# A change to a kernel

A Trainium2 kernel in raw Bass. Each change is traced through the code before it is run; then its result is given, and at the end why.

## The inputs

From the reference program:

~~~python
D_MODEL = 1024
BATCH = 1
SEQ = 256
DEPTH = 1
N_META = 16
BLOCK = 128
PAD_FRONT = BLOCK - N_META
N_HEADS = 8
QK_NOPE = 64
QK_ROPE = 32
V_DIM = 64
Q_LORA = 256
KV_LORA = 128
ROPE_THETA = 10000.0
ATTN_SCALE = (QK_NOPE + QK_ROPE) ** -0.5
ATTN_WIDTH = N_HEADS * V_DIM
CONV_DIM = 512
CONV_GROUPS = 8
CONV_W = 3
MIX_WIDTH = ATTN_WIDTH + CONV_DIM
IN_COLS = Q_LORA + KV_LORA + QK_ROPE + 3 * CONV_DIM
SPLITS = [Q_LORA, Q_LORA + KV_LORA, Q_LORA + KV_LORA + QK_ROPE,
          Q_LORA + KV_LORA + QK_ROPE + CONV_DIM, Q_LORA + KV_LORA + QK_ROPE + 2 * CONV_DIM]
N_GROUPS = 4
EXPERTS_PER_GROUP = 8
N_EXPERTS = N_GROUPS * EXPERTS_PER_GROUP
TOP_K = 2
D_FF = 256
EPS = 1e-6
NEG_INF = -1e30
CHUNK = 64
Q_BLOCK = 128
DA_HEADS = 4
DA_HEAD_DIM = 64
DA_V_DIM = 2 * DA_HEAD_DIM
DA_WIDTH = DA_HEADS * DA_V_DIM
ALIBI_MAX = 8.0
RET_HEADS = 4
RET_QK_DIM = 64
RET_V_DIM = 128
RET_WIDTH = RET_HEADS * RET_V_DIM
MIX_WIDTH_2 = DA_WIDTH + RET_WIDTH
DA_V_COLS = DA_WIDTH
def setup_inputs(seed=0):
    out = dict(first_inputs(seed))
    for name, value in second_inputs(seed + 1).items():
        if name != "x":
            out[name + "_2"] = value
    return out
def setup_inputs(seed=0):
    import zlib
    import numpy as np
    out = dict(_drawn_inputs(seed))
    spreads = {}
    factors = {'b_group_router': 3.972,
     'attn_norm_g_2': 2.908,
     'da_lambda_q2_2': 7.501,
     'da_lambda_k2_2': 5.629,
     'da_subln_g_2': 7.81,
     'ffn_norm_g_2': 3.974,
     'router_group_b_2': 8.0,
     'router_expert_b_2': 8.0,
     'final_norm_g_2': 8.045,
     'da_lambda_q1_2': 8.0}
    for name, (base, spread) in spreads.items():
        noise = np.random.default_rng([zlib.crc32(name.encode()), seed]).standard_normal(out[name].shape)
        drawn = base * np.exp(spread * noise) if base else spread * noise
        out[name] = __import__('jax').numpy.asarray(drawn.astype(out[name].dtype))
    for name, factor in factors.items():
        out[name] = (out[name] * factor).astype(out[name].dtype)
    return out
~~~

## The kernel

This version passes the check below. Parts that the changes do not touch are left out, as marked.

~~~python
from contextlib import ExitStack
import numpy as np
import concourse.bass as bass
from concourse import mybir
ALU = mybir.AluOpType
ACT = mybir.ActivationFunctionType
F32 = mybir.dt.float32
I32 = mybir.dt.int32
F32R = mybir.dt.float32r
AX = mybir.AxisListType.X
P = 128
D = 1024
KC = D // P
TOK = 256
TT = TOK // P
META = 16
COLS = META + TOK
# ... lines 18 to 20 left out
QK = NOPE + ROPE
QL, KVL = 256, 128
# ... lines 23 to 26 left out
DH = 4
# ... lines 28 to 30 left out
LN_GAMMA = [float(np.log1p(-np.exp2(-5.0 - h))) for h in range(DH)]
SLOPES = [float(np.exp2(-8.0 * (h + 1) / DH)) for h in range(DH)]
GROUPS, PER_GROUP, EXPERTS = 4, 8, 32
CAP = 64
SLOTS = 2 * TOK
PAIRS = EXPERTS // 2
MAX_ROUNDS = TOK // CAP
RING = 12
CH = 2048
def stream_of_phase_one(t):
# ... lines 41 to 47 left out
    block(w_in, ZC + CONV, ZC + 2 * CONV)
    out.append((t["w_uq"][0].rearrange("(p c) n -> p c n", c=2), (2, HEADS * QK)))
    out.append((t["w_ukv"][0].rearrange("p (c n) -> p c n", c=1), (1, HEADS * (NOPE + VD))))
    block(w_in, ZC + 2 * CONV, ZC + 3 * CONV)
# ... lines 52 to 60 stand in the diff
    w_out = t["w_out_2"][0].rearrange("(c p) n -> p c n", p=P)
    out = []
    for b in range(6):
        for k in range(0, KC, 4):
            out.append((w_in[:, k:k + 4, 512 * b:512 * b + 512], (4, 512)))
# ... lines 66 to 83 left out
def two_block_kernel(nc, t, out):
    ctx = ExitStack()
    with ctx:
# ... lines 87 to 108 left out
        def ev(name):
            name = SHARED[name][0] if name in SHARED else name
            if name not in events:
                events[name] = ctx.enter_context(nc.semaphore(name))
            return events[name]
        def nth(name, n):
            if (name, n) in LAST_CHUNK:
                return chunk_used, LAST_CHUNK[name, n]
            return ev(name), (SHARED[name][1] if name in SHARED else 0) + n
        ring = sb("ring", [P, RING, CH])
        h = sb("h", [P, TT, D])
        xs = sb("xs", [P, TT, D])
        xT = sb("xT", [P, KC, COLS])
        gain_row = sb("gain_row", [P, D])
        ident = sb("ident", [P, P])
        ones = sb("ones", [P, P])
        before = sb("before", [P, P])
# ... lines 126 to 132 left out
        iota = sb("iota", [P, CAP])
# ... lines 134 to 141 left out
        ps = ctx.enter_context(nc.psum_tensor("ps", [P, 8, 512], F32))
# ... lines 143 to 162 left out
        rstd = tiny(3)
# ... lines 164 to 166 left out
        fine_root = tiny(4)
        fine_r = tiny(2, 2)
# ... lines 169 to 174 left out
        lam_a = tiny(2)
        lam_b = tiny(2)
# ... lines 177 to 203 left out
        with nc.sbuf_tensor("work", [P, 17664], F32) as work:
            pass
        UNDER = 12288
# ... lines 207 to 216 left out
        mix = a(TT, D)
# ... lines 218 to 233 left out
        from_one_i = pr.rearrange("p a b c -> p (a b c)")[:, 0:SLOTS].bitcast(I32)
        m = carve(work)
        xgP = m(KC, SLOTS + CAP)
        xg2 = m(2, KC, P)
        sil = m(512)
# ... lines 239 to 244 stand in the diff
        routed = m(TT, EXPERTS)
        mask1 = m(TT, EXPERTS)
        mask2 = m(TT, EXPERTS)
# ... lines 248 to 260 stand in the diff
        onehot = exact(TT, SLOTS)
        y_high = exact(D, start=0)
        y_low = exact(D)
        scat = exact(TT, P)
        assert UNDER + parts.shape[1] <= 17664
# ... lines 266 to 281 left out
        landed = [ctx.enter_context(nc.semaphore(f"landed{s}")) for s in range(RING)]
        chunk_used = ev("chunk_used")
        phase_one = stream_of_phase_one(t)
# ... lines 285 to 290 left out
        TURN = {"m1": 1, "m2": 2}
        EARLIER = {"m1": 0, "m2": PAIRS}
        n = len(phase_one)
        for cfg, after in zip(moes, (phase_two, [])):
# ... lines 295 to 317 left out
        def _(sp):
            def load(n0, spec, turn, per_turn):
                src, shape = spec
                n_free = n0 - RING + 1
# ... lines 322 to 327 stand in the diff
            for j, spec in enumerate(phase_one):
                load(j, spec, 0, 0)
            for cfg, rest in zip(moes, (phase_two, [])):
                tag = cfg["tag"]
                for p0, turns in LOOPS:
                    if turns == 1:
# ... lines 334 to 339 stand in the diff
                        for k in range(2):
                            specs = pair_chunks(cfg["gate"], cfg["up"], cfg["down"], cfg["ff"], i * 2 + (p0 + k))
                            for j, spec in enumerate(specs):
                                load(cfg["base"] + (p0 + k) * cfg["per"] + j, spec, i, 2 * cfg["per"])
                sp.wait_ge(ev("rounds"), TURN[tag])
                extra, earlier_x = extra_rounds(sp, tag)
                with sp.If(extra > 0):
                    with sp.Fori(0, extra) as r:
                        with sp.Fori(0, PAIRS) as q:
                            specs = pair_chunks(cfg["gate"], cfg["up"], cfg["down"], cfg["ff"], q)
                            for j, (src, shape) in enumerate(specs):
                                if j % 2 == 0:
                                    sp.wait_ge(ev(f"{tag}_x_used"), (r * PAIRS + q) * cfg["per"] + j)
                                dst = spare[j % 2][:, 0:shape[0] * shape[1]].rearrange("p (a b) -> p a b", b=shape[1])
                                sp.dma_start(dst, src).then_inc(ev(f"{tag}_x_landed{j % 2}"), 16)
                for j, spec in enumerate(rest):
                    load(cfg["next"] + j, spec, 0, 0)
            for tt in range(TT):
                sp.wait_ge(ev("result"), tt + 1)
                sp.dma_start(out[0, tt * P:(tt + 1) * P, :], xs[:, tt, :]).then_inc(ev("stored"), 16)
            sp.wait_ge(ev("stored"), 16 * TT)
# ... lines 361 to 366 left out
        def _(pool):
            def keep_where(v, op, fill, base, pattern, mult):
                return pool.affine_select(out=v, in_=v, compare_op=op, fill=fill, base=base, pattern=pattern,
                                          channel_multiplier=mult)
            pool.memset(ident[:, :], 0.0).then_inc(ev("g0"), 1)
# ... lines 372 to 375 left out
            keep_where(ident[:, :], ALU.not_equal, 1.0, 0, [[-1, P]], 1).then_inc(ev("tables_ready"), 1)
            keep_where(before[:, :], ALU.is_ge, 0.0, -1, [[1, P]], -1).then_inc(ev("tables_ready"), 1)
            keep_where(mask, ALU.is_ge, NEG, META + P, [[-1, COLS]], 1).then_inc(ev("tables_ready"), 1)
            pool.iota(iota_i[:, :], pattern=[[1, CAP]], base=0, channel_multiplier=0).then_inc(ev("tables_ready"), 1)
            pool.iota(pos_i[:, 3:4], pattern=[[1, 1]], base=0, channel_multiplier=1).then_inc(ev("tables_ready"), 1)
            pool.iota(from_one_i, pattern=[[1, SLOTS]], base=1, channel_multiplier=0).then_inc(ev("tables_ready"), 1)
# ... lines 382 to 398 left out
            def squares_sum(src, dst, waits, tag, done):
                n = 0 if tag == "conv" else 2 * CC - 2
                for c in range(CC):
# ... lines 402 to 406 left out
                    if c:
                        add = pool.tensor_tensor(dst, dst, sq[:, 2, :], ALU.add)
                        if c == CC - 1:
                            add.then_inc(ev(done), 1)
                            pool.wait_ge(*nth(done, 1))
                        else:
                            add.then_inc(ev("sq_step"), 1)
# ... lines 414 to 434 stand in the diff
                return ev(f"{cfg['tag']}_x_used"), n * cfg["per"] + j
            return chunk_used, n * cfg["per"] + (cfg["base"] + j)
        def moe_scalar(act, cfg):
            tag, ff, per = cfg["tag"], cfg["ff"], cfg["per"]
            gates = KC * ff // CH * 2
# ... lines 440 to 446 left out
            def bring(pair, buf, done):
                for e in range(2):
                    act.activation(xg2[:, buf, :, CAP * e:CAP * e + CAP], xgP[:, :, window(2 * pair + e)], ACT.Copy)\
                        .then_inc(done, 1)
            def pair(n, m, sfx="", bring_next=None):
                if bring_next is not None:
# ... lines 453 to 458 stand in the diff
                act.wait_ge(*products_done(cfg, m, per, sfx))
# ... lines 460 to 466 stand in the diff
                act.wait_ge(ev("xgP_odd"), 4 * turn + 2 * half + 2)
                act.activation(xg2[:, 0, 4 * half:4 * half + 4, CAP:2 * CAP], xgP[:, 4 * half:4 * half + 4, second],
                               ACT.Copy).then_inc(ev("xg"), 1)
# ... lines 470 to 475 stand in the diff
                    for k in range(2):
                        pair(first + p0 + k, p0 + k, "", (p0 + k + 1, (k + 1) % 2) if p0 + k + 1 < PAIRS else None)
                else:
# ... lines 479 to 481 left out
            act.wait_ge(ev("rounds"), TURN[tag])
# ... lines 483 to 490 left out
            act.wait_ge(ev("experts_summed"), earlier_x * 2 + extra * PAIRS + TURN[tag])
        def moe_vector(dve, cfg, chain):
            tag, ff, per = cfg["tag"], cfg["ff"], cfg["per"]
# ... lines 494 to 506 left out
            def take_gathered(f):
                dve.wait_ge(ev("gathered"), KC * (TURN[tag] - 1) + f + 1)
                dve.tensor_scalar(xgP[:, f, 0:SLOTS], ps[:, 4 + f % 4, :], gk[:, cfg["gains"], f:f + 1], None, ALU.mult)\
                    .then_inc(ev("xgP_even"), 1)
            def hidden(n, m, sfx=""):
                dve.wait_ge(ev(f"sil{sfx}"), n + 1)
                dve.wait_ge(*products_done(cfg, m, ups, sfx))
                dve.tensor_tensor(hs[:, 0:ff], sil[:, 0:ff], ps[:, 5, 0:ff], ALU.mult).then_inc(ev(f"h{sfx}"), 1)
# ... lines 515 to 530 left out
            def one_pair(p, n):
                build_weighted(p, n)
                hidden(n, p)
                take_scatter(n)
# ... lines 535 to 540 stand in the diff
            one_pair(0, EARLIER[tag])
            with dve.Fori(1, PAIRS) as p:
                one_pair(p, p + EARLIER[tag])
            dve.wait_ge(ev("rounds"), TURN[tag])
            extra, earlier_x = extra_rounds(dve, tag)
            with dve.If(extra > 0):
                with dve.Fori(0, extra) as r:
                    dve.wait_ge(ev("experts_summed"), r * PAIRS + (earlier_x * 2 + TURN[tag]))
# ... lines 549 to 560 left out
            dve.wait_ge(ev("experts_summed"), earlier_x * 2 + extra * PAIRS + TURN[tag])
        def moe_tensor(pe, cfg):
            tag, ff, per = cfg["tag"], cfg["ff"], cfg["per"]
            fc = ff // P
            rows_ = CH // ff
            turn_ = TURN[tag] - 1
            def gather():
                for f in range(KC):
# ... lines 569 to 575 stand in the diff
                        for tt in range(TT):
                            mm = pe.matmul(ps[:, 4 + f % 4, :], v[:, tt, f::KC].bitcast(F32R),
                                           onehot[:, tt, :].bitcast(F32R), start=(k + tt == 0), stop=(k + tt == 2))
                    mm.then_inc(ev("gathered"), 1)
            def gates_and_ups(get, used, n, odd, first=False, sfx=""):
# ... lines 581 to 583 left out
                for which in range(2):
                    for k0 in range(0, KC, rows_):
# ... lines 586 to 589 left out
                        for k in range(rows_):
                            for e in range(2):
                                slots = xg2[:, odd, k0 + k, CAP * e:CAP * e + CAP]
                                if first and e == 0:
                                    slots = xgP[:, k0 + k, 0:CAP]
                                mm = pe.matmul(ps[CAP * e:CAP * e + CAP, 4 + which, 0:ff], slots, chunks[e][:, k, :],
                                               start=(k0 + k == 0), stop=(k0 + k == KC - 1), skip_group_check=True)
                                if k == rows_ - 1:
# ... lines 598 to 603 stand in the diff
                    tr = pe.transpose(ps[:, 6, c * P:(c + 1) * P], hs[:, c:ff:fc], ident[:, :])
                tr.then_inc(ev(f"hTp{sfx}"), 1)
            def turn_weights(n, sfx=""):
                pe.wait_ge(ev(f"wonehot{sfx}"), n + 1)
                for tt in range(TT):
                    tr = pe.transpose(ps[:, 7, tt * P:(tt + 1) * P], wonehot[:, tt, :], ident[:, :])
                tr.then_inc(ev(f"scatp{sfx}"), 1)
            def down(get, used, j, n, sfx=""):
                pe.wait_ge(ev(f"hT{sfx}"), n + 1)
# ... lines 613 to 636 left out
            def two_pairs(q, q_first, turn, first):
                def getter(odd):
                    n0 = cfg["base"] + (2 * q_first + odd) * per
                    def get(j, shape):
                        views = []
                        for e in range(2):
                            slot, lap = (n0 + j + e) % RING, (n0 + j + e) // RING
                            pe.wait_ge(landed[slot], turn * (16 * (2 * per // RING)) + 16 * (lap + 1))
# ... lines 645 to 647 left out
                for odd in range(2):
                    n = q * 2 + (EARLIER[tag] + odd)
                    first_pair = first and not odd
                    if not first_pair:
# ... lines 652 to 663 stand in the diff
            two_pairs(0, 0, 0, True)
            with pe.Fori(0, PAIRS // 2 - 2) as i:
                two_pairs(i + 1, 1, i, False)
            two_pairs(PAIRS // 2 - 1, PAIRS // 2 - 1, 0, False)
# ... lines 668 to 670 left out
            pe.wait_ge(ev("rounds"), TURN[tag])
            extra, earlier_x = extra_rounds(pe, tag)
            with pe.If(extra > 0):
                with pe.Fori(0, extra) as r:
                    with pe.Fori(0, PAIRS) as q:
                        n = earlier_x * 2 + (r * PAIRS + q)
                        used = ev(f"{tag}_x_used")
                        def get(j, shape):
                            turn = r * PAIRS + q
                            for e in range(2):
                                pe.wait_ge(ev(f"{tag}_x_landed{e}"), (turn * (per // 2) + (j // 2 + 1)) * 16)
# ... lines 682 to 690 left out
        def route(dve, tag, chain):
            A = lg[:, :, 0:GROUPS]
            E = lg[:, :, GROUPS:36]
            def over(v, n):
                return v.unsqueeze(2).broadcast_to([P, TT, n])
            def first_of(values, top, hit, ids, lowest, mask_out, n):
                chain(dve.tensor_tensor(hit, values, over(top, n), ALU.is_ge))
                chain(dve.scalar_tensor_tensor(hit, hit, -64.0, ids, ALU.mult, ALU.add))
                chain(dve.tensor_reduce(lowest, hit, AX, ALU.min))
                chain(dve.tensor_tensor(mask_out, hit, over(lowest, n), ALU.is_equal))
            ids4 = iota[:, 0:GROUPS].unsqueeze(1).broadcast_to([P, TT, GROUPS])
            ids32 = iota[:, 0:EXPERTS].unsqueeze(1).broadcast_to([P, TT, EXPERTS])
            chain(dve.memset(first_slot[:, 0:1], 0.0))
            dve.wait_ge(ev("router_pe"), 3 * TURN[tag] - 1)
            chain(dve.tensor_copy(lg, ps[:, 7, 0:72].rearrange("p (t e) -> p t e", t=TT)))
            chain(dve.tensor_reduce(r_gmax, A, AX, ALU.max))
            dve.tensor_tensor(r_gd, A, over(r_gmax, GROUPS), ALU.subtract).then_inc(ev("router_diff"), 1)
            first_of(A, r_gmax, r_geq, ids4, r_gi, r_gm, GROUPS)
            chain(dve.tensor_scalar(r_pen, r_gm, 1.0, 1e30, ALU.subtract, ALU.mult))
            def grouped(v):
                return v.rearrange("p t (g e) -> p t g e", g=GROUPS)
            def per_group(v):
                return v.unsqueeze(3).broadcast_to([P, TT, GROUPS, PER_GROUP])
            chain(dve.tensor_tensor(grouped(em), grouped(E), per_group(r_gm), ALU.mult))
            chain(dve.tensor_tensor(grouped(em), grouped(em), per_group(r_pen), ALU.add))
            chain(dve.tensor_reduce(r_m1, em, AX, ALU.max))
            first_of(em, r_m1, e_t, ids32, r_i1, mask1, EXPERTS)
            chain(dve.scalar_tensor_tensor(em, mask1, -2e30, em, ALU.mult, ALU.add))
            chain(dve.tensor_reduce(r_m2, em, AX, ALU.max))
            dve.tensor_tensor(r_dd, r_m2, r_m1, ALU.subtract).then_inc(ev("router_diff"), 1)
            first_of(em, r_m2, e_t, ids32, r_i2, mask2, EXPERTS)
            dve.tensor_tensor(routed, mask1, mask2, ALU.add).then_inc(ev("routed"), 1)
        def weigh_experts(dve, tag, chain):
            def over(v, n):
                return v.unsqueeze(2).broadcast_to([P, TT, n])
            dve.wait_ge(ev("router_exp"), 2 * TURN[tag] - 1)
            chain(dve.tensor_reduce(r_gsum, r_ge, AX, ALU.add))
            chain(dve.reciprocal(r_gw, r_gsum))
            dve.wait_ge(ev("router_exp"), 2 * TURN[tag])
            chain(dve.tensor_scalar(r_e1, r_e, 1.0, None, ALU.add))
            chain(dve.reciprocal(r_w1, r_e1))
            chain(dve.tensor_tensor(r_w1, r_w1, r_gw, ALU.mult))
            chain(dve.tensor_tensor(r_w2, r_w1, r_e, ALU.mult))
            chain(dve.tensor_tensor(comb, mask1, over(r_w1, EXPERTS), ALU.mult))
            chain(dve.tensor_tensor(e_t, mask2, over(r_w2, EXPERTS), ALU.mult))
            chain(dve.tensor_tensor(comb, comb, e_t, ALU.add))
        def place(dve, tag, chain):
            dve.wait_ge(ev("router_pe"), 3 * TURN[tag])
            pos = ps[:, 7, 128:192].rearrange("p (t e) -> p t e", t=TT)
            chain(dve.tensor_tensor_scan(first_slot[:, 1:EXPERTS + 1], ones[:, 0:EXPERTS], ps[:, 7, 192:224], 0.0,
                                         ALU.mult, ALU.add))
            first = first_slot[:, 0:EXPERTS].unsqueeze(1).broadcast_to([P, TT, EXPERTS])
            chain(dve.scalar_tensor_tensor(slot_of, pos, 1.0, first, ALU.add, ALU.add))
            chain(dve.tensor_tensor(slot_of, slot_of, routed, ALU.mult))
            for tt in range(TT):
                chain(dve.max(top8[:, tt, :], slot_of[:, tt, :]))
            for tt in range(TT):
                chain(dve.tensor_scalar(onehot[:, tt, :].bitcast(F32R), from_one[:, :], top8[:, tt, 0:1], None,
                                        ALU.is_equal))
                dve.scalar_tensor_tensor(onehot[:, tt, :].bitcast(F32R), from_one[:, :], top8[:, tt, 1:2],
                                         onehot[:, tt, :], ALU.is_equal, ALU.add).then_inc(ev("onehot"), 1)
# ... lines 752 to 761 stand in the diff
            chain(dve.tensor_reduce(rnd[:, 3:4], rnd[:, 0:3], AX, ALU.add))
            dve.tensor_copy(rounds_i[:, TURN[tag] - 1:TURN[tag]], rnd[:, 3:4]).then_inc(ev("rounds"), 1)
        def route_scalar(act, tag):
            act.wait_ge(ev("router_pe"), 3 * TURN[tag] - 2)
            act.activation(lgT[0:36, :], ps[0:36, 6, 0:TOK], ACT.Identity, bias=br[:, :]).then_inc(ev("lgT"), 1)
            act.wait_ge(ev("router_diff"), 2 * TURN[tag] - 1)
            act.activation(r_ge, r_gd, ACT.Exp).then_inc(ev("router_exp"), 1)
            act.wait_ge(ev("router_diff"), 2 * TURN[tag])
            act.activation(r_e, r_dd, ACT.Exp).then_inc(ev("router_exp"), 1)
        def logits(pe, tag, tt):
            pe.wait_ge(ev("wr"), 32 * TURN[tag])
# ... lines 773 to 775 left out
            if tt:
                mm.then_inc(ev("router_pe"), 1)
        def turn_logits(pe, tag):
            pe.wait_ge(ev("lgT"), TURN[tag])
            for tt in range(TT):
                tr = pe.transpose(ps[:, 7, 36 * tt:36 * tt + 36], lgT[0:36, tt * P:(tt + 1) * P], ident[0:36, 0:36])
            tr.then_inc(ev("router_pe"), 1)
        def positions_of(pe, tag):
            pe.wait_ge(ev("routed"), TURN[tag])
            r0, r1 = routed[:, 0, :], routed[:, 1, :]
            pe.matmul(ps[:, 7, 128:160], before[:, :], r0, start=True, stop=True)
            pe.matmul(ps[:, 7, 160:192], before[:, :], r1, start=True, stop=False)
            pe.matmul(ps[:, 7, 160:192], ones[:, :], r0, start=False, stop=True)
            pe.matmul(ps[:, 7, 192:224], ones[:, :], r0, start=True, stop=False)
            pe.matmul(ps[:, 7, 192:224], ones[:, :], r1, start=False, stop=True).then_inc(ev("router_pe"), 1)
# ... lines 791 to 797 left out
        TURN_BANKS = {"n1": (2, 3, 4, 5), "n2": (4, 5, 6, 7), "n3": (5, 6, 7, 0)}
        def mean_square(act, tag, tt, src, junk, wait, parts=P):
# ... lines 800 to 805 left out
        def one_over(dve, tag, tt, chain, parts=P):
            dve.wait_ge(ev("root"), nth_row(tag, tt))
            chain(dve.reciprocal(rstd[0:parts, tt:tt + 1], root[0:parts, tt:tt + 1]))
# ... lines 809 to 827 left out
        def turn_tokens(pe, tag, tt):
            pe.wait_ge(ev("xs_ready"), STAGES_XS[tag] + tt + 1)
            for k in range(KC):
                tr = pe.transpose(ps[:, TURN_BANKS[tag][2 * tt + k // 4], k % 4 * P:(k % 4 + 1) * P], xs[:, tt, k::KC],
# ... lines 832 to 834 left out
        def take_turned(dve, tag, g, tt):
            for b in range(2 - tt):
                dve.wait_ge(ev("turned"), STAGES_TURNED[tag] + 2 * tt + b + 1)
                dve.tensor_tensor(xT[:, 4 * b:4 * b + 4, META + tt * P:META + (tt + 1) * P],
                                  ps[:, TURN_BANKS[tag][2 * tt + b], :].rearrange("p (k t) -> p k t", k=4),
                                  gk[:, g, 4 * b:4 * b + 4].unsqueeze(2).broadcast_to([P, 4, P]), ALU.mult)\
                    .then_inc(ev("xT_vector"), 1)
        def take_last_turned(act, tag, g):
            act.wait_ge(ev("turned"), STAGES_TURNED[tag] + 4)
            for k in range(4, KC):
                act.activation(xT[:, k, META + P:COLS], ps[:, TURN_BANKS[tag][3], (k - 4) * P:(k - 3) * P], ACT.Copy,
                               scale=gk[:, g, k:k + 1]).then_inc(ev("xT_scalar"), 1)
# ... lines 847 to 857 left out
        def _(act):
# ... lines 859 to 890 left out
            act.activation(kT[NOPE:QK, :, :], ps[0:ROPE, 1, 0:COLS].unsqueeze(1).broadcast_to([ROPE, HEADS, COLS]),
                           ACT.Copy).then_inc(ev("kr_ready"), 1)
# ... lines 893 to 915 left out
            for g in range(4):
# ... lines 917 to 921 left out
                act.activation(u[:, g, 0:TOK], conv[:, g, :], ACT.Copy, scale=cols[:, 16 + g:17 + g])\
                    .then_inc(ev("convG_ready"), 1)
            act.wait_ge(ev("attnT_raw"), 2)
# ... lines 925 to 930 stand in the diff
            act.wait_ge(*nth("pcp", 2))
            for tt in range(TT):
                for half in range(2):
                    act.activation(mix[:, tt, 512 * half:512 * half + 512], ps[:, 2 + 2 * tt + half, :],
                                   ACT.Copy, scale=fine_r[:, 0, tt:tt + 1]).then_inc(ev("mixc"), 1)
            for tt in range(TT):
                mean_square(act, "o1", tt, mix[:, tt, :], xs[:, tt, :], (ev("mixa"), tt + 1))
                mean_square(act, "n1", tt, h[:, tt, :], xs[:, tt, :], nth("mixed1", tt + 1))
            act.wait_ge(ev("params_in"), 144)
            act.dma_start(gain_row[:, :], t["post_ffn_norm"].broadcast_to([P, D])).then_inc(ev("gain_row"), 16)
# ... lines 941 to 956 stand in the diff
            for tt in range(TT):
                mean_square(act, "o2", tt, ps[:, 2 * tt:2 * tt + 2, :], xs[:, tt, :].rearrange("p (a b) -> p a b", a=2),
                            (ev("experts_summed"), 1))
            for tt in range(TT):
                mean_square(act, "n2", tt, h[:, tt, :], xs[:, tt, :], nth("h_two", tt + 1))
            act.wait_ge(*nth("h_two", TT))
            act.dma_start(gain_row[:, :], t["final_norm_g_2"].rearrange("(a n) -> a n", a=1).broadcast_to([P, D]))\
                .then_inc(ev("gain_row"), 16)
            take_last_turned(act, "n2", 2)
            for c in range(DH):
                act.wait_ge(*nth("kdp", c + 1))
                act.activation(kdT[:, c, :], ps[:, 4 + c, 0:TOK], ACT.Copy).then_inc(ev("kd_ready"), 1)
            for tt in range(TT):
                act.wait_ge(*nth("vdp", tt + 1))
                act.activation(vda[:, tt, :], ps[:, tt, :], ACT.Copy).then_inc(ev("vd_ready"), 1)
# ... lines 972 to 977 left out
            for c in range(4):
                act.wait_ge(*nth("rp", c + 1))
                act.activation(rT[:, c, :], ps[:, c, 0:TOK], ACT.Copy).then_inc(ev("r_ready"), 1)
            exps2(1, sd1)
            for tt in range(TT):
                act.wait_ge(*nth("vrp", tt + 1))
                act.activation(vr[:, tt, :], ps[:, 4 + tt, :], ACT.Copy).then_inc(ev("vr_ready"), 1)
# ... lines 985 to 989 left out
            for tt in range(TT):
                for kind, bank in ((0, 1 + 2 * tt), (1, 2 + 2 * tt)):
# ... lines 992 to 998 left out
                    act.activation(hroot[:, tt, 4 * kind:4 * kind + 4], hss[:, tt, 4 * kind:4 * kind + 4], ACT.Sqrt,
                                   bias=eps).then_inc(ev("hroot"), 1)
# ... lines 1001 to 1020 left out
        def _(dve):
            count = [0]
            def chain(ins):
                count[0] += 1
                ins.then_inc(ev("vector_chain"), 1)
                dve.wait_ge(ev("vector_chain"), count[0])
# ... lines 1027 to 1033 left out
                dve.tensor_scalar(xs[:, tt, :], h[:, tt, :], rstd[:, tt:tt + 1], None, ALU.mult).then_inc(ev("xs_ready"), 1)
            one_over(dve, "n0", 2, chain, META)
            dve.tensor_scalar(metan, meta, rstd[0:META, 2:3], None, ALU.mult).then_inc(ev("xs_ready"), 1)
# ... lines 1037 to 1129 left out
            for g in range(4):
# ... lines 1131 to 1141 left out
                dve.tensor_copy(pT[0:META, 1 + tt, :, :] if tt == 0 else pT[0:META, 2, :, :],
                                ps[0:META, 2:6, COLS:COLS + P]).then_inc(ev("pT_ready"), 1)
                dve.wait_ge(*nth("gbp", g + 1))
                dve.tensor_tensor(conv[:, g, :], ps[:, 0, 0:TOK], conv[:, g, :], ALU.mult).then_inc(ev("conv_ready"), 1)
                if g % 2:
# ... lines 1147 to 1173 stand in the diff
            chain(dve.tensor_copy(decay[:, 0, P:TOK], dist[:, P:TOK]))
            chain(dve.scalar_tensor_tensor(dist[:, P:TOK], decay[:, 0, P:TOK], -1.0, decay[:, 0, P:TOK], ALU.mult, ALU.max))
            chain(dve.memset(dist[0:64, P + 64:TOK], 1e33))
            for hh in range(DH):
                chain(dve.tensor_scalar(bias[:, hh, :], dist, -SLOPES[hh], None, ALU.mult))
            dve.tensor_copy(rnd[:, 0:1], eps).then_inc(ev("dist_ready"), 1)
            dve.wait_ge(*nth("lag_i_ready", 1))
            dve.tensor_copy(dist, dist_i).then_inc(ev("lag_ready"), 1)
            dve.wait_ge(ev("lams_in"), 64)
            chain(dve.tensor_tensor(lams[:, 0:2, :], lams[:, 0:2, :], lams[:, 2:4, :], ALU.mult))
# ... lines 1184 to 1195 stand in the diff
                one_over(dve, "o2", tt, chain)
                chain(dve.scalar_tensor_tensor(xs[:, tt, :].rearrange("p (a b) -> p a b", a=2), ps[:, 2 * tt:2 * tt + 2, :],
                                               rstd[:, tt:tt + 1], gain_row[:, :].rearrange("p (a b) -> p a b", a=2),
                                               ALU.mult, ALU.mult))
                dve.tensor_tensor(h[:, tt, :], h[:, tt, :], xs[:, tt, :], ALU.add).then_inc(ev("h_two"), 1)
            for tt in range(TT):
                one_over(dve, "n2", tt, chain)
                dve.tensor_scalar(xs[:, tt, :], h[:, tt, :], rstd[:, tt:tt + 1], None, ALU.mult).then_inc(ev("xs_ready"), 1)
# ... lines 1204 to 1209 left out
            for mp in range(2):
                dve.scalar_tensor_tensor(sd0[:, 4 * mp:4 * mp + 4, :], ps[:, 2 + mp, :].rearrange("p (h k) -> p h k", h=DH),
                                         DD ** -0.5, bias[:, :, P:TOK], ALU.mult, ALU.add).then_inc(ev("biased0"), 1)
# ... lines 1213 to 1215 left out
            for mp in range(2):
                dve.scalar_tensor_tensor(sd1[:, 4 * mp:4 * mp + 4, :],
                                         ps[:, 4 + 2 * mp:6 + 2 * mp, :].rearrange("p a (h k) -> p (a h) k", h=2),
                                         DD ** -0.5, bias, ALU.mult, ALU.add).then_inc(ev("biased1"), 1)
# ... lines 1220 to 1261 left out
                dve.tensor_scalar(xs[:, tt, :], h[:, tt, :], rstd[:, tt:tt + 1], None, ALU.mult).then_inc(ev("xs_ready"), 1)
# ... lines 1263 to 1275 left out
        def _(pe):
            def chunk(n, spec):
                pe.wait_ge(landed[n % RING], 16 * (n // RING + 1))
                return chunk_view(n % RING, spec[1])
# ... lines 1280 to 1310 left out
            for c in range(2):
                for tt in range(TT):
                    tr = pe.transpose(ps[:, 7, c * TOK + tt * P:c * TOK + (tt + 1) * P], zq[:, tt, c:QL:2], ident[:, :])
# ... lines 1314 to 1351 left out
            for j, bank in enumerate((5, 2, 3, 4)):
# ... lines 1353 to 1355 left out
                for hh in range(4):
                    tr = pe.transpose(ps[0:QK, bank, hh * P:(hh + 1) * P], qs[:, tt, h0 + hh, :], ident[:, :])
# ... lines 1358 to 1370 left out
            def weigh_values(g):
# ... lines 1372 to 1378 left out
                for lo, n_, bank, _ in blocks:
                    for hh in range(4):
                        dst = ps[0:n_, 2 + hh, COLS:COLS + P] if bank is None else ps[0:n_, bank, hh * P:(hh + 1) * P]
                        tr = pe.transpose(dst, pr[:, g % 2, hh, lo:lo + n_], ident[:, :])
# ... lines 1383 to 1408 left out
            def project(n, lhs, out_bank, done, total, before_tile=None):
                for tt in range(TT):
                    if before_tile:
                        before_tile(tt)
                    for j in range(total // 2):
# ... lines 1414 to 1419 left out
                        if tt:
                            mm.then_inc(chunk_used, 1)
# ... lines 1422 to 1428 left out
            pe.wait_ge(ev("attnT_raw"), 2)
# ... lines 1430 to 1433 left out
            mm.then_inc(ev("fine_ms"), 1)
            pe.wait_ge(ev("attnG_ready"), 4)
            pe.wait_ge(ev("fine_root"), 1)
            project(12, gc, lambda tt, half: [6, 7, 0, 1][2 * tt + half], ev("pap"), 4)
            pe.wait_ge(ev("mixc"), 4)
            for tt in range(TT):
                turn_tokens(pe, "n1", tt)
# ... lines 1441 to 1469 stand in the diff
                turn_tokens(pe, "n2", tt)
            turned(pe, "n2", 1)
            base2 = moes[0]["next"]
            def by_token(n, banks, done, wait=None):
                if wait:
                    pe.wait_ge(*wait)
                for tt in range(TT):
                    for j in range(2):
# ... lines 1478 to 1481 left out
                        if tt:
                            mm.then_inc(chunk_used, 1)
# ... lines 1484 to 1505 left out
            for j in range(3):
                pe.wait_ge(ev("a_ready"), 1 + (j > 0))
                pe.wait_ge(*nth("r_ready", 4))
                for hh in range(DH):
                    src = sd0[:, hh, :] if j == 0 else sd1[:, hh, (j - 1) * P:j * P]
                    tr = pe.transpose(ps[:, j, hh * P:(hh + 1) * P], src, ident[:, :])
# ... lines 1512 to 1538 left out
            def turn_heads(tt):
                if tt:
                    pe.wait_ge(*nth("gr_ready", 2))
                for kind in range(2):
# ... lines 1543 to 1545 left out
                    for c in range(DH):
                        tr = pe.transpose(ps[:, 5 + j if j < 3 else 0, c * P:(c + 1) * P], src[:, tt, c * P:(c + 1) * P],
# ... lines 1548 to 1582 left out
~~~

## The check

Each version is built for the chip and then run in the instruction-level simulator with its race detector on. The run must end, and the outputs must be finite and agree with the reference within bounds. A version can fail by a data race, a semaphore race, a deadlock, NaN or inf, wrong values, a read of memory that it has not written, or a refusal by the build. The simulator fills memory that was never written with NaN and refuses most reads of bytes that still belong to an earlier tile.

## Change 1, to the kernel above

~~~diff
--- before.py
+++ after.py
@@ -52,9 +52,6 @@
     block(w_in, ZC, ZC + CONV)
     for c in (4, 6, 0, 2):
         out.append((w_out[:, c:c + 2, :], (2, D)))
-    for name in ("w_sh_gate", "w_sh_up"):
-        out.append((t[name][0].rearrange("(p c) n -> p c n", c=KC), (KC, 256)))
-    out.append((t["w_sh_down"][0].rearrange("(p c) n -> p c n", c=2), (2, D)))
     return out
 def stream_of_phase_two(t):
     w_in = t["w_in_2"][0].rearrange("(p c) n -> p c n", c=KC)
@@ -239,6 +236,8 @@
         hs = m(512)
         hT = m(4, P)
         y = m(D)
+        bias = m(DH, TOK, start=9344)
+        decay = m(DH, TOK)
         wonehot = m(TT, P)
         comb = m(TT, EXPERTS)
         posm = m(TT, EXPERTS)
@@ -248,13 +247,14 @@
         em = m(TT, EXPERTS)
         e_t = m(TT, EXPERTS)
         slot_of = m(TT, EXPERTS)
-        bias = m(DH, TOK)
-        decay = m(DH, TOK)
-        dist = m(TOK)
-        assert 4608 + 2048 + 1536 + 1024 + 256 + 8 * 64 + 2048 + 256 <= UNDER
+        assert 9344 + 2048 + 256 + 8 * 64 <= UNDER
         lg = m(TT, 36, start=KC * (SLOTS + CAP))
         lgT = m(TOK)
         dist_i = y[:, 0:TOK].bitcast(I32)
+        dist = y[:, TOK:2 * TOK]
+        shared_in = work[:, 512:512 + 2 * CH].rearrange("p (w k n) -> p w k n", w=2, k=KC)
+        shared_hs = y[:, 0:512].rearrange("p (t n) -> p t n", t=TT)
+        shared_hT = y[:, 512:1024].rearrange("p (j s) -> p j s", s=P)
         exact = carve(parts)
         xs_high = exact(TT, D)
         xs_low = exact(TT, D)
@@ -322,6 +322,16 @@
                 if not isinstance(turn, int) or n_free + turn * per_turn > 0:
                     sp.wait_ge(chunk_used, turn * per_turn + n_free)
                 sp.dma_start(chunk_view(n0 % RING, shape), src).then_inc(landed[n0 % RING], 16)
+            def load_shared(n):
+                if n == RING + 12:
+                    sp.wait_ge(ev("fine_ms"), 1)
+                    for w, name in enumerate(("w_sh_gate", "w_sh_up")):
+                        sp.dma_start(shared_in[:, w, :, :], t[name][0].rearrange("(p c) n -> p c n", c=KC))\
+                            .then_inc(ev("shared_in"), 16)
+                if n == RING + 14:
+                    sp.wait_ge(ev("xs_low"), TT)
+                    sp.dma_start(xs[:, :, :], t["w_sh_down"][0].rearrange("(p c) n -> p c n", c=2))\
+                        .then_inc(ev("shared_down_in"), 16)
             for tt in range(TT):
                 sp.dma_start(h[:, tt, :], t["x"][0, tt * P:(tt + 1) * P, :]).then_inc(ev(f"x_in{tt}"), 16)
             sp.dma_start(meta, t["meta_tokens"][:, :]).then_inc(ev("meta_in"), 16)
@@ -334,6 +344,8 @@
                         for k in range(2):
                             specs = pair_chunks(cfg["gate"], cfg["up"], cfg["down"], cfg["ff"], p0 + k)
                             for j, spec in enumerate(specs):
+                                if tag == "m1":
+                                    load_shared(cfg["base"] + (p0 + k) * cfg["per"] + j)
                                 load(cfg["base"] + (p0 + k) * cfg["per"] + j, spec, 0, 0)
                         continue
                     with sp.Fori(0, turns) as i:
@@ -414,21 +426,21 @@
                             n += 1
                             pool.wait_ge(ev("sq_step"), n)
             squares_sum(conv, sq[:, 0, :], [(ev("conv_ready"), c + 1) for c in range(CC)], "conv", "conv_sq_ready")
+            pool.wait_ge(ev("attnT_raw"), TT)
+            pool.iota(dist_i, pattern=[[-1, TOK]], base=P, channel_multiplier=1).then_inc(ev("dist_i_ready"), 1)
             squares_sum(attnT, sq[:, 1, :], [(ev("attnT_raw"), TT)] * CC, "attn", "attn_sq_ready")
+            pool.wait_ge(ev("dist_ready"), 1)
+            pool.iota(dist_i, pattern=[[1, TOK]], base=0, channel_multiplier=-1).then_inc(ev("lag_i_ready"), 1)
+            pool.wait_ge(ev("decay_raw"), DH)
+            keep_where(decay, ALU.is_ge, 0.0, 0, [[0, DH], [1, TOK]], -1).then_inc(ev("decay_ready"), 1)
             def split_tokens(tag):
                 for tt in range(TT):
-                    pool.wait_ge(ev("xs_ready"), {"m1": 4, "m2": 8}[tag] + tt)
+                    pool.wait_ge(ev("xs_ready"), {"m1": 5, "m2": 9}[tag])
                     pool.tensor_copy(xs_high[:, tt, :].bitcast(F32R), xs[:, tt, :]).then_inc(ev("xs_high"), 1)
                     pool.wait_ge(ev("xs_high"), 2 * TURN[tag] - 1 + tt)
                     pool.tensor_tensor(xs_low[:, tt, :].bitcast(F32R), xs[:, tt, :], xs_high[:, tt, :], ALU.subtract)\
                         .then_inc(ev("xs_low"), 1)
-            pool.wait_ge(*nth("mixed1", TT))
-            pool.iota(dist_i, pattern=[[-1, TOK]], base=P, channel_multiplier=1).then_inc(ev("dist_i_ready"), 1)
             split_tokens("m1")
-            pool.wait_ge(ev("dist_ready"), 1)
-            pool.iota(dist_i, pattern=[[1, TOK]], base=0, channel_multiplier=-1).then_inc(ev("lag_i_ready"), 1)
-            pool.wait_ge(ev("decay_raw"), DH)
-            keep_where(decay, ALU.is_ge, 0.0, 0, [[0, DH], [1, TOK]], -1).then_inc(ev("decay_ready"), 1)
             split_tokens("m2")
         def products_done(cfg, n, j, sfx=""):
             if sfx:
@@ -453,6 +465,10 @@
                     bring(*bring_next, ev("xg"))
                 act.wait_ge(*products_done(cfg, m, gates, sfx))
                 act.activation(sil[:, 0:ff], ps[:, 4, 0:ff], ACT.Silu).then_inc(ev(f"sil{sfx}"), 1)
+                if tag == "m1" and isinstance(n, int) and n == 0:
+                    act.wait_ge(ev("sh_hTp"), 1)
+                    act.activation(shared_hT, ps[:, 7, :].rearrange("p (j s) -> p j s", s=P), ACT.Copy)\
+                        .then_inc(ev("sh_hT"), 1)
                 act.wait_ge(ev(f"hTp{sfx}"), n + 1)
                 act.activation(hT[:, 0:ff // P, :], ps[:, 6, 0:ff].rearrange("p (c s) -> p c s", s=P), ACT.Copy)\
                     .then_inc(ev(f"hT{sfx}"), 1)
@@ -460,7 +476,7 @@
                 act.activation(y[:, 512:1024], ps[:, 7, :], ACT.Copy, scale=slot_weight).then_inc(ev(f"y1{sfx}"), 1)
             take_gathered(1)
             take_gathered(3)
-            act.wait_ge(ev("placed"), 5 * TURN[tag])
+            act.wait_ge(ev("placed"), 5 * TURN[tag] - 1)
             second = window(1)
             for half in range(2):
                 act.wait_ge(ev("xgP_even"), 4 * turn + 2 * half + 2)
@@ -470,6 +486,7 @@
                 if half == 0:
                     take_gathered(5)
                     take_gathered(7)
+            act.wait_ge(ev("placed"), 5 * TURN[tag])
             first = EARLIER[tag]
             for p0, turns in LOOPS:
                 if turns == 1:
@@ -535,6 +552,8 @@
                 take_y(n)
             for f in range(0, KC, 2):
                 take_gathered(f)
+                if f == 0:
+                    dve.memset(xgP[:, :, SLOTS:SLOTS + CAP], 0.0).then_inc(ev("placed"), 1)
             if tag == "m2":
                 weigh_experts(dve, tag, chain)
             count_rounds(dve, tag, chain)
@@ -569,7 +588,7 @@
                     if f == 0:
                         pe.wait_ge(ev("onehot"), TT * TURN[tag])
                     if f == 3:
-                        pe.wait_ge(ev("placed"), 5 * TURN[tag])
+                        pe.wait_ge(ev("placed"), 5 * TURN[tag] - 1)
                     if f >= 4:
                         pe.wait_ge(ev("xgP_odd" if f % 2 else "xgP_even"), 4 * turn_ + (f - 4) // 2 + 1)
                     for k, v in enumerate((xs_high, xs_low)):
@@ -598,6 +617,20 @@
                                     mm.then_inc(used, 1)
                         j += 2
                 return j
+            def turn_shared():
+                for tt in range(TT):
+                    for c in range(2):
+                        tr = pe.transpose(ps[:, 7, (2 * tt + c) * P:(2 * tt + c + 1) * P], shared_hs[:, tt, c::2],
+                                          ident[:, :])
+                tr.then_inc(ev("sh_hTp"), 1)
+            def shared_down():
+                pe.wait_ge(ev("shared_down_in"), 16)
+                for tt in range(TT):
+                    for half in range(2):
+                        for c in range(2):
+                            pe.matmul(ps[:, 2 * tt + half, :], shared_hT[:, 2 * tt + c, :],
+                                      xs[:, c, 512 * half:512 * half + 512],
+                                      start=(c == 0), stop=False, skip_group_check=True)
             def turn_hidden(n, sfx=""):
                 pe.wait_ge(ev(f"h{sfx}"), n + 1)
                 for c in range(fc):
@@ -652,12 +685,19 @@
                         done = q * 2 + (EARLIER[tag] + odd - 1)
                     opens = tag == "m2" and first and odd
                     j = gates_and_ups(getter(odd), chunk_used, n, odd, first_pair)
+                    shared = tag == "m1" and first_pair
+                    if shared:
+                        turn_shared()
                     if not first_pair:
                         scatter(done, 0, opens, False)
                     turn_hidden(n)
                     if not first_pair:
                         scatter(done, 1, opens, False)
+                    if shared:
+                        pe.wait_ge(ev("sh_hT"), 1)
                     turn_weights(n)
+                    if shared:
+                        shared_down()
                     down(getter(odd), chunk_used, j, n)
             pe.wait_ge(ev("xs_low"), TT * TURN[tag])
             gather()
@@ -752,10 +792,9 @@
             chain(dve.scalar_tensor_tensor(posm, pos, 1.0, routed, ALU.add, ALU.mult))
             dve.tensor_reduce(r_c, ps[:, 7, 192:224], AX, ALU.max).then_inc(ev("placed"), 1)
             dve.tensor_copy(starts_i[:, :], first_slot[:, 0:EXPERTS]).then_inc(ev("placed"), 1)
-            dve.memset(xgP[:, :, SLOTS:SLOTS + CAP], 0.0).then_inc(ev("placed"), 1)
             dve.tensor_scalar(posm, posm, -1.0, None, ALU.add).then_inc(ev("placed"), 1)
             dve.tensor_copy(slot_no[:, :], iota[:, :]).then_inc(ev("placed"), 1)
-            dve.wait_ge(ev("placed"), 5 * TURN[tag])
+            dve.wait_ge(ev("placed"), 5 * TURN[tag] - 1)
         def count_rounds(dve, tag, chain):
             for k in range(1, MAX_ROUNDS):
                 chain(dve.tensor_scalar(rnd[:, k - 1:k], r_c, float(CAP * k), None, ALU.is_gt))
@@ -925,6 +964,11 @@
             for c in range(CC):
                 act.activation(gc[:, c, 0:TOK], attnT[:, c, :], ACT.Copy, scale=cols[:, 12 + c:13 + c])\
                     .then_inc(ev("attnG_ready"), 1)
+            act.wait_ge(ev("lag_ready"), 1)
+            for hh in range(DH):
+                act.activation(decay[:, hh, :], dist, ACT.Exp, scale=LN_GAMMA[hh]).then_inc(ev("decay_raw"), 1)
+            act.wait_ge(ev("lam_a"), 1)
+            act.activation(lam_b, lam_a, ACT.Exp).then_inc(ev("lam_b"), 1)
             act.wait_ge(ev("fine_ms"), 1)
             act.activation(fine_root, ps[:, 1, 0:4], ACT.Sqrt, bias=eps).then_inc(ev("fine_root"), 1)
             act.wait_ge(ev("fine_r"), 1)
@@ -941,16 +985,9 @@
             take_last_turned(act, "n1", 1)
             act.wait_ge(ev("br"), 32)
             route_scalar(act, "m1")
-            act.wait_ge(ev("lag_ready"), 1)
-            for hh in range(DH):
-                act.activation(decay[:, hh, :], dist, ACT.Exp, scale=LN_GAMMA[hh]).then_inc(ev("decay_raw"), 1)
-            act.wait_ge(ev("lam_a"), 1)
-            act.activation(lam_b, lam_a, ACT.Exp).then_inc(ev("lam_b"), 1)
-            for tt in range(TT):
-                act.wait_ge(chunk_used, 16)
+            for tt in range(TT):
+                act.wait_ge(ev("sh_gates"), tt + 1)
                 act.activation(sil[:, 256 * tt:256 * tt + 256], ps[:, 4 + tt, 0:256], ACT.Silu).then_inc(ev("sh_sil"), 1)
-            act.wait_ge(ev("sh_hTp"), 1)
-            act.activation(hT, ps[:, 6, :].rearrange("p (c s) -> p c s", s=P), ACT.Copy).then_inc(ev("sh_hT"), 1)
             act.wait_ge(ev("router_pe"), 1)
             load_router(act, "router_group_w_2", "router_group_b_2", "router_expert_w_2", "router_expert_b_2")
             moe_scalar(act, moes[0])
@@ -1147,27 +1184,6 @@
                     dve.wait_ge(ev("atp"), tt + 1)
                     dve.tensor_copy(attnT[:, :, tt * P:(tt + 1) * P], ps[:, 1, :].rearrange("p (c t) -> p c t", c=4))\
                         .then_inc(ev("attnT_raw"), 1)
-            dve.wait_ge(ev("fine_root"), 1)
-            dve.reciprocal(fine_r.rearrange("p a b -> p (a b)"), fine_root).then_inc(ev("fine_r"), 1)
-            dve.wait_ge(ev("fine_r"), 1)
-            dve.wait_ge(ev("mixc"), 4)
-            dve.wait_ge(ev("gain_row"), 16)
-            for tt in range(TT):
-                dve.wait_ge(*nth("pap", tt + 1))
-                part = mix[:, tt, :].rearrange("p (a b) -> p a b", a=2)
-                dve.scalar_tensor_tensor(part, ps[:, (6, 0)[tt]:(8, 2)[tt], :], fine_r[:, 1, tt:tt + 1], part,
-                                         ALU.mult, ALU.add).then_inc(ev("mixa"), 1)
-                if tt:
-                    take_turned(dve, "n1", 1, 0)
-                one_over(dve, "o1", tt, chain)
-                chain(dve.scalar_tensor_tensor(mix[:, tt, :], mix[:, tt, :], rstd[:, tt:tt + 1], gain_row[:, :],
-                                               ALU.mult, ALU.mult))
-                dve.tensor_tensor(h[:, tt, :], h[:, tt, :], mix[:, tt, :], ALU.add).then_inc(ev("mixed1"), 1)
-                one_over(dve, "n1", tt, chain)
-                dve.tensor_scalar(xs[:, tt, :], h[:, tt, :], rstd[:, tt:tt + 1], None, ALU.mult).then_inc(ev("xs_ready"), 1)
-            take_turned(dve, "n1", 1, 1)
-            route(dve, "m1", chain)
-            weigh_experts(dve, "m1", chain)
             dve.wait_ge(*nth("dist_i_ready", 1))
             chain(dve.tensor_copy(dist, dist_i))
             chain(dve.tensor_scalar(decay[:, 0, 0:P], dist[:, 0:P], 1.0, None, ALU.mult))
@@ -1184,12 +1200,33 @@
             dve.tensor_reduce(lam_a, lams[:, 0:2, :], AX, ALU.add).then_inc(ev("lam_a"), 1)
             dve.wait_ge(ev("lam_b"), 1)
             chain(dve.scalar_tensor_tensor(lam, lam_b[:, 0:1], LAMBDA_INIT, lam_b[:, 1:2], ALU.add, ALU.subtract))
+            dve.wait_ge(ev("fine_root"), 1)
+            dve.reciprocal(fine_r.rearrange("p a b -> p (a b)"), fine_root).then_inc(ev("fine_r"), 1)
+            dve.wait_ge(ev("fine_r"), 1)
+            dve.wait_ge(ev("mixc"), 4)
+            dve.wait_ge(ev("gain_row"), 16)
+            for tt in range(TT):
+                dve.wait_ge(*nth("pap", tt + 1))
+                part = mix[:, tt, :].rearrange("p (a b) -> p a b", a=2)
+                dve.scalar_tensor_tensor(part, ps[:, (6, 0)[tt]:(8, 2)[tt], :], fine_r[:, 1, tt:tt + 1], part,
+                                         ALU.mult, ALU.add).then_inc(ev("mixa"), 1)
+                if tt:
+                    take_turned(dve, "n1", 1, 0)
+                one_over(dve, "o1", tt, chain)
+                chain(dve.scalar_tensor_tensor(mix[:, tt, :], mix[:, tt, :], rstd[:, tt:tt + 1], gain_row[:, :],
+                                               ALU.mult, ALU.mult))
+                dve.tensor_tensor(h[:, tt, :], h[:, tt, :], mix[:, tt, :], ALU.add).then_inc(ev("mixed1"), 1)
+                one_over(dve, "n1", tt, chain)
+                dve.tensor_scalar(xs[:, tt, :], h[:, tt, :], rstd[:, tt:tt + 1], None, ALU.mult).then_inc(ev("xs_ready"), 1)
+            take_turned(dve, "n1", 1, 1)
+            route(dve, "m1", chain)
+            weigh_experts(dve, "m1", chain)
             for tt in range(TT):
                 dve.wait_ge(ev("sh_sil"), tt + 1)
-                dve.wait_ge(chunk_used, 16)
-                dve.tensor_tensor(hs[:, 256 * tt:256 * tt + 256], sil[:, 256 * tt:256 * tt + 256],
+                dve.tensor_tensor(shared_hs[:, tt, :], sil[:, 256 * tt:256 * tt + 256],
                                   ps[:, 4 + tt, 256:512], ALU.mult).then_inc(ev("sh_h"), 1)
-            place(dve, "m1", chain)
+                if tt == 0:
+                    place(dve, "m1", chain)
             moe_vector(dve, moes[0], chain)
             dve.wait_ge(ev("gain_row"), 32)
             for tt in range(TT):
@@ -1441,29 +1478,17 @@
                 turned(pe, "n1", tt)
                 logits(pe, "m1", tt)
             turn_logits(pe, "m1")
-            for which in range(2):
-                w = chunk(14 + which, phase_one[14 + which])
-                for tt in range(TT):
+            pe.wait_ge(ev("shared_in"), 32)
+            for tt in range(TT):
+                for which in range(2):
                     for k in range(KC):
                         mm = pe.matmul(ps[:, 4 + tt, 256 * which:256 * which + 256],
-                                       xT[:, k, META + tt * P:META + (tt + 1) * P], w[:, k, :],
+                                       xT[:, k, META + tt * P:META + (tt + 1) * P], shared_in[:, which, k, :],
                                        start=(k == 0), stop=(k == KC - 1))
-                mm.then_inc(chunk_used, 1)
-            positions_of(pe, "m1")
+                mm.then_inc(ev("sh_gates"), 1)
+                if tt == 0:
+                    positions_of(pe, "m1")
             pe.wait_ge(ev("sh_h"), 2)
-            for tt in range(TT):
-                for c in range(2):
-                    tr = pe.transpose(ps[:, 6, (2 * tt + c) * P:(2 * tt + c + 1) * P],
-                                      hs[:, 256 * tt + c:256 * tt + 256:2], ident[:, :])
-            tr.then_inc(ev("sh_hTp"), 1)
-            w = chunk(16, phase_one[16])
-            pe.wait_ge(ev("sh_hT"), 1)
-            for tt in range(TT):
-                for half in range(2):
-                    for c in range(2):
-                        mm = pe.matmul(ps[:, 2 * tt + half, :], hT[:, 2 * tt + c, :], w[:, c, 512 * half:512 * half + 512],
-                                       start=(c == 0), stop=False, skip_group_check=True)
-            mm.then_inc(chunk_used, 1)
             moe_tensor(pe, moes[0])
             pe.wait_ge(*nth("h_two", 2))
             for tt in range(TT):
~~~

### Trace

1. The diff, hunk by hunk.
- `stream_of_phase_one`: three shared-expert chunks (14, 15, 16) removed.
- Carve: `bias` moved to 9344, followed by `decay` and `wonehot`. `dist` becomes y[256:512]; `shared_in` is work[512:4608]; `shared_hs` and `shared_hT` are the halves of `y`.
- SP: `load_shared(n)` added, with semaphores `shared_in` and `shared_down_in`, called in the `turns == 1` branch for m1.
- Pool: the iotas and the decay select move earlier; the `xs_ready` threshold becomes 5 or 9.
- ACT: pair 0 copies `shared_hT` from bank 7; `placed` thresholds change; decay and lam exps move earlier; `sh_gates` replaces `chunk_used`.
- DVE: the xgP tail memset leaves `place` and follows `take_gathered(0)`; the dist and lam work moves before `fine_root`; `shared_hs` is written and `place` sits between its two halves.
- PE: gates per token tile into banks 4 and 5; `turn_shared` uses bank 7; `shared_down` uses banks 0 to 3, after a wait for `shared_down_in`.

2. Layout. xgP takes 8*576 = 4608 words, xg2 2048 (to 6656), sil to 7168, hs to 7680, hT to 8192, y to 9216. `bias` runs 9344 to 10368, `decay` to 11392, `wonehot` to 11648, and eight arrays of 64 words to 12160. UNDER is 12288, so it fits. Which phase-one buffers lie at 8192 to 11392 when the early iota and `bias` writes occur is left out, so nothing is concluded there.

3. Does `shared_in` collide with xgP? It covers words 512 to 4608. `take_gathered(0)` writes 0 to 511 only. The memset and the ACT takes write above that. DVE has waited `sh_sil` 2, and ACT itself waited `sh_gates` 2, before those writes. No conflict follows.

4. `placed` counts. `place` now gives four increments (r_c, starts_i, posm, slot_no), and the memset gives the fifth. For m1 the waits are 4, 4, 4 and later 5; for m2 they are 9, 9, 9 and 10. DVE issues the fifth only after `gathered` 1, and PE needs `placed` only at f == 3. There is no cycle. Can ACT read the unset tail after waiting only for 4? `window(1)` starts at expert 1's slot, at most 256, so it ends by 320, below 512. All later windows follow the wait for 5. Closed.

5. Banks. PE writes bank 5 for tt = 1 while ACT and DVE read bank 4, which are separate banks. PE reaches `gather` only after `sh_h` 2, which comes after `place`; DVE's reads of banks 4 and 5 are finished. Bank 7 is rewritten at f == 3 after `placed` 4, and DVE's last read of it is r_c, earlier. The Trainium skill, PSUM page, asks for semaphores between engines per bank and quadrant; these waits supply them.

6. The early chain: Pool waits `attnT_raw` 2 and gives `dist_i_ready`; DVE gives `dist_ready`; Pool writes the second iota; DVE gives `lag_ready`; ACT writes decay; DVE gives `lam_a`; ACT gives `lam_b`. ACT's earlier wait needs `attnT_raw`, which DVE has already given. No printed edge closes a cycle here.

7. Producers for the new waits. `shared_in` 32 is met by two DMAs issued when `n == RING + 12`, that is 24. `shared_down_in` 16 is met by one DMA issued when `n == RING + 14`, that is 26. Which n reach `load_shared`?
- The removed PE lines name chunks 14, 15 and 16 as the shared ones, the last appended. `project(12, ..., 4)` takes 12 and 13. So phase one is now 14 chunks long, `n = len(phase_one)` is 14, and the m1 base follows from it.
- `per`: D_FF is 256 and CH is 2048, so rows_ = 8. Gates take 2 chunks per pair and ups take 2. Down holds 2*1024 words per expert, 2 chunks. per = 6, and 2 * per // RING = 1 agrees with the landed formula.
- The call stands only under `turns == 1`, for `for k in range(2)`. The definition of LOOPS is left out, but PE runs `two_pairs(0, ...)`, a Fori over PAIRS//2 - 2 = 6, and a final `two_pairs(7, ...)`. LOOPS walks the same pairs.
- First static trip: pair 0 gives n = 14 to 19, pair 1 gives n = 20 to 25. Here 24 is met at pair 1, j = 4. The Fori covers pairs 2 to 13, n = 26 to 97, and its body has no `load_shared`. The last trip, pairs 14 and 15, gives n = 98 to 109.

So 26 belongs to the dynamic loop, and the down-weight DMA is never emitted.

8. Could another reading reach 26? An expert width of 512 would make per = 12, and pair 1 would start at 26. The only printed expert width is D_FF = 256, which also matches the 256 columns of the shared weights. The cfg table and the base assignment are left out, but the printed constants give 6 and 14. With the old base 17 the static trip ran 17 to 28 and would have contained 26; removing three chunks moves it out.

9. What happens to the wait? In pair 0 PE runs the gates, `turn_shared`, `turn_hidden`, `turn_weights`, then `pe.wait_ge(ev("shared_down_in"), 16)`. No other printed line increments that semaphore. PE stops there, pair 0's down never runs, and chunk_used stays at 14 plus the four gate and up chunks, 18. SP's Fori soon waits for more, while ACT and DVE wait for pair 0's down product.

10. The remaining xs access: had the DMA been issued, `xs_low` 2 covers Pool's reads, and its first writer afterwards is ACT's o2 junk write, behind `experts_summed`. This does not alter step 9.

11. Weighing: the layout, `placed` and banks close by printed lines, and the overlap of early `bias` with phase one cannot be read. The missing producer of `shared_down_in` is certain on every schedule if per is 6 and base is 14. The forecast is a hang of PE in pair 0 of m1; the doubt rests on the left-out cfg and LOOPS lines.

Verdict before the run: it deadlocks (chance of passing: 27 in 100).

### Result

The version deadlocked.

~~~text
DeadlockException: Deadlock detected!
simulate(): machine quiescent with 42 timeline(s) still parked — deadlock:
  core 0 I-140: parked on SemWait { wait: SyncWait { sync_type: semaphore, id: 112, ant_name: Some("chunk_used"), wait_mode: sem_ge_reg, wait_value: None, wait_reg: Some("SP_tmp_137") }, receive_overhead_ns: 0 }
  core 0 I-2231: parked on SemWait { wait: SyncWait { sync_type: semaphore, id: 237, ant_name: Some("y0p"), wait_mode: sem_ge_imm, wait_value: Some(1), wait_reg: None }, receive_overhead_ns: 11 }
  core 0 I-3426: parked on SemWait { wait: SyncWait { sync_type: semaphore, id: 255, ant_name: Some("shared_down_in"), wait_mode: sem_ge_imm, wait_value: Some(16), wait_reg: None }, receive_overhead_ns: 29 }
[cut]
~~~

## Trying a fix

Step 7 found this fault and step 9 its effect: I-3426 is parked on `shared_down_in` at 16, I-2231 on `y0p` at 1, and I-140 on `chunk_used`; the list is cut. The trigger must drop to 25, the last static number. The exposed copy must also follow PE's reads of `xs`.

~~~diff
--- before.py
+++ after.py
@@ -329,6 +329,7 @@
                         sp.dma_start(shared_in[:, w, :, :], t[name][0].rearrange("(p c) n -> p c n", c=KC))\
                             .then_inc(ev("shared_in"), 16)
-                if n == RING + 14:
+                if n == RING + 13:
                     sp.wait_ge(ev("xs_low"), TT)
+                    sp.wait_ge(ev("router_pe"), 1)
                     sp.dma_start(xs[:, :, :], t["w_sh_down"][0].rearrange("(p c) n -> p c n", c=2))\
                         .then_inc(ev("shared_down_in"), 16)
~~~

Number 25 is the last of pair 1, so the copy is issued before the dynamic loop. Neither wait depends on chunk 25: `xs_low` follows `xs_ready` 5, and `router_pe` 1 follows the second tile's transposes of `xs`, which `xs_low` alone does not cover. No count changes. The remaining risk is a hidden race: `shared_in`, `bias` or `decay` may overlap phase-one buffers whose carving is left out. Chance of passing: 77 in 100.

The patched version passed the check.

The pass confirms that the `shared_down_in` DMA is now issued; the patched version was not run on a chip. The patch cures the fault, but load 25 now queues behind `xs_low` and `router_pe`; issuing the DMA just after that load would spare it. The `router_pe` wait was not tested alone. "The last static number" is false: pairs 14 and 15 give 98 to 109, and 24 would also be emitted, so 25 is not a "must".

## Why change 1 failed

The rule comes from the code: a DMA guarded by a Python test on `n` exists only if a call made while the kernel is built passes that `n`. With three more chunks in phase one the base was 17, and the first static trip, 17 to 28, would have contained 26. Before the change the down weights were chunk 16 of the stream, loaded by `load` into the ring, with its own `landed` count.

The order on `xs` has its own rule: the DMA that overwrites it has to follow every engine's reads and writes of the old contents. `xs_low` 2 speaks for Pool and, through `xs_ready` 5 and DVE's `take_turned` of the first tile, for PE's first-tile transposes, but not for PE's second-tile transposes.

A chip would hang too (not run): the program lacks the increment, and the Trainium skill's page on debugging hangs lists unsatisfiable semaphore waits as a cause.

The trace in hindsight. The forecast was right. Steps 7 and 9 decided it, and they hold. Step 10 is incomplete, because it names only Pool's reads. PE's n1 transposes of the second tile of `xs` had no printed order before the down DMA, which the failing version never issued; the patched version waits for `router_pe` 1. The results agree with the cfg and LOOPS values that steps 7 and 8 inferred for the left-out lines, since `shared_down_in` stayed below 16 with the test at 26 and the run passed with it at 25; they do not print them. Step 2 left open the early `bias` and `decay` writes over phase-one buffers; the patched version keeps that layout and the simulator reports nothing there.

To carry over. When a one-time DMA hangs on a build-time chunk number, recompute base and chunks per pair, and check that the number falls in a statically emitted trip, not in a `Fori` body, and that the issuing engine can reach it before the consumer's wait stops the loads. Numbers 98 to 109 are emitted, but SP cannot reach them while PE waits in pair 0. When its destination is reused, list every engine that may still read or write it.
